# A change to a kernel

A Trainium2 kernel in raw Bass. Each change is traced through the code before it is run; then its result is given, and at the end why.

## The inputs

From the reference program:

~~~python
D_MODEL = 1024
BATCH = 1
SEQ = 256
DEPTH = 1
CONV_DIM = 512
CONV_WIDTH = 3
N_HEADS = 16
N_KV_HEADS = 4
HEAD_DIM = 64
GROUP = N_HEADS // N_KV_HEADS
CMP_LEN = 32
CMP_STRIDE = 16
CMP_HIDDEN = 256
SEL_LEN = 64
SEL_TOP = 16
WINDOW = 512
Q_BLOCK = 64
N_NSA_BRANCHES = 3
D_FF = -(-8 * D_MODEL // (3 * 256)) * 256
EPS = 1e-6
Q_COLS = N_HEADS * HEAD_DIM
KV_COLS = N_KV_HEADS * HEAD_DIM
IN_SIZES = (CONV_DIM, CONV_DIM, CONV_DIM, Q_COLS,
            KV_COLS, KV_COLS, KV_COLS, KV_COLS, KV_COLS, KV_COLS,
            N_NSA_BRANCHES * N_HEADS, D_MODEL, D_MODEL)
IN_COLS = sum(IN_SIZES)
MIX_WIDTH = D_MODEL
DA_HEADS = 4
DA_QK_DIM = 64
DA_V_DIM = 2 * DA_QK_DIM
DA_WIDTH = DA_HEADS * DA_V_DIM
GLA_HEADS = 4
GLA_V_DIM = 64
GLA_K_DIM = GLA_V_DIM // 2
GLA_WIDTH = GLA_HEADS * GLA_V_DIM
GLA_GATE_RANK = 16
GLA_GATE_NORM = 16.0
GLA_CHUNK = 64
POOL_WINDOWS = (2, 4, 8, 16)
POOL_GROUPS = 4
POOL_WIDTH = MIX_WIDTH - DA_WIDTH - GLA_WIDTH
DA_V_COLS = DA_WIDTH
def setup_inputs(seed=0):
    out = dict(first_inputs(seed))
    for name, value in second_inputs(seed + 1).items():
        if name != "x":
            out[name + "_2"] = value
    return out
def setup_inputs(seed=0):
    import zlib
    import numpy as np
    out = dict(_drawn_inputs(seed))
    spreads = {}
    factors = {'cmp_pos_k': 21.53, 'lambda_vecs_2': 4.532, 'gla_gate_b_2': 5.755}
    for name, (base, spread) in spreads.items():
        noise = np.random.default_rng([zlib.crc32(name.encode()), seed]).standard_normal(out[name].shape)
        drawn = base * np.exp(spread * noise) if base else spread * noise
        out[name] = jnp.asarray(drawn.astype(out[name].dtype))
    for name, factor in factors.items():
        out[name] = (out[name] * factor).astype(out[name].dtype)
    return out
~~~

## The kernel

This version passes the check below. Parts that the changes do not touch are left out, as marked.

~~~python
import math
import numpy as np
from contextlib import ExitStack
import concourse.bass as bass
from concourse import mybir
F32 = mybir.dt.float32
F32R = mybir.dt.float32r
I32 = mybir.dt.int32
BF16 = mybir.dt.bfloat16
ALU = mybir.AluOpType
ACT = mybir.ActivationFunctionType
AX = mybir.AxisListType
S = 256
DM = 1024
EPS = 1e-6
# ... lines 16 to 20 left out
LAM_INIT = 0.8 - 0.6 * math.exp(-0.3 * 0)
class Own:
    def __init__(self, e, sem):
        self.e, self.sem, self.n = e, sem, 0
    def step(self, instruction):
        instruction.then_inc(self.sem, 1)
        self.n += 1
    def wait(self):
        self.e.wait_ge(self.sem, self.n)
# ... lines 30 to 32 left out
    def take(self, n, sem, value):
        if n in self.until:
            self.e.wait_ge(*self.until[n])
        self.until[n] = (sem, value)
def flatten(v):
    return v.rearrange("p a b -> p (a b)")
def halves(h):
    return slice(512 * h, 512 * h + 512)
def program(nc, A, out):
    with ExitStack() as ctx:
        def sb(name, shape, dt=F32):
            return ctx.enter_context(nc.sbuf_tensor(name, shape, dt))
        def sem(name):
            return ctx.enter_context(nc.semaphore("s_" + name))
        X = sb("X", [128, 2, DM])
        TOK = sb("TOK", [128, 2, DM])
# ... lines 49 to 53 left out
        QT = sb("QT", [128, 2, 4, S])
        KT = sb("KT", [128, 2, 2, S])
        VV = sb("VV", [128, 2, 2, S])
        PR = sb("PR", [128, 2, 512])
        PT = sb("PT", [128, 2, 512])
        SGC = sb("SGC", [128, 8, S])
        SGA = sb("SGA", [128, 8, S])
        UP = sb("UP", [128, 2, 272])
        CG = sb("CG", [128, 2, S])
        TMP = sb("TMP", [128, 2, 512])
        ident = sb("ident", [128, 128])
# ... lines 65 to 68 left out
        VT = sb("VT", [128, 52])
# ... lines 70 to 75 left out
        SM = sb("SM", [128, 10, 16])
        NW = sb("NW", [128, 3, 32])
        ST = sb("ST", [128, 32])
# ... lines 79 to 81 left out
        ones = sb("ones", [128, 128])
        RR = sb("RR", [128, S])
# ... lines 84 to 90 stand in the diff
        BLOCKS = [AA[:, 12 + 4 * kv:16 + 4 * kv, :, :].rearrange("p c a n -> p (c a n)").rearrange("p (a n) -> p a n", a=2)
                  for kv in range(2)]
# ... lines 93 to 95 left out
        SCALED2 = [flatten(v[:, :, :]) for v in (PR, TMP)]
        SCRAP2 = flatten(PT[:, :, :])
        QK = flatten(SGC[:, :, :]).rearrange("p (t n) -> p t n", t=2)
        V2 = flatten(SGA[:, 0:4, :]).rearrange("p (t n) -> p t n", t=2)
        GQ, GK, LR, ONES = QT[:, 1, 0, :], QT[:, 1, 1, :], QT[:, 1, 2, :], QT[:, 1, 3, :]
        GV, GR = SGA[:, 4:6, :], SGA[:, 6:8, :]
        KT2 = KT[:, :, :, :].rearrange("p a b c -> p (a b c)").rearrange("p (h k) -> p h k", h=4)
        QT2 = VV[:, :, :, :].rearrange("p a b c -> p (a b c)").rearrange("p (h k) -> p h k", h=4)
        P2 = flatten(SGC[:, :, :]).rearrange("p (k m n) -> p k m n", k=2, m=2)
        G4 = flatten(PR[:, :, :]).rearrange("p (k n) -> p k n", k=4)
        E1, E2, LA, BB = G4[:, 0, :], G4[:, 1, :], G4[:, 2, :], G4[:, 3, :]
        KE, KEN = LA, CG[:, 0, :]
        STA = TMP[:, :, :].rearrange("p a (b n) -> p (a b) n", b=2)
        AT = TOK[:, :, 768:1024].rearrange("p t (h q) -> p h t q", h=4)
        GO = TOK[:, :, 512:768]
        GAIN = TMP[:, 0, :]
        MX = 8
# ... lines 113 to 115 left out
        gain_in = [sem("gain0_in"), sem("gain1_in")]
        rows_in, first_in, second_in = sem("rows_in"), sem("first_in"), sem("second_in")
# ... lines 118 to 128 stand in the diff
        turn_pe, turn_hi, turn_lo = sem("turn_pe"), sem("turn_hi"), sem("turn_lo")
        keys_pe, keys_sb = sem("keys_pe"), sem("keys_sb")
# ... lines 131 to 139 left out
        score_pe, masked_sb, most_sb, exp_sb = sem("score_pe"), sem("masked_sb"), sem("most_sb"), sem("exp_sb")
# ... lines 141 to 147 left out
        diag_sb, spread_pe, spread_sb = sem("diag_sb"), sem("spread_pe"), sem("spread_sb")
        fg_pe, fg_low, fg_sb, normed_sb, silu_sb = (sem(n) for n in ("fg_pe", "fg_low", "fg_sb", "normed_sb", "silu_sb"))
        fu_pe, fu_low, fu_sb, ff_sb, ff_hi, ff_lo = (sem(n) for n in ("fu_pe", "fu_low", "fu_sb", "ff_sb", "ff_hi", "ff_lo"))
        mean_sb, root_sb, factor2 = sem("mean_sb"), sem("root_sb"), sem("factor2")
        tm_pe, tm_sb, fm_pe, fm_sb = sem("tm_pe"), sem("tm_sb"), sem("fm_pe"), sem("fm_sb")
        lam_dve, lam_act, scales_sb = sem("lam_dve"), sem("lam_act"), sem("scales_sb")
        qk_sum = sem("qk_sum")
        qk_sq, qkn_sb, qkturn_pe, qkturn_sb = sem("qk_sq"), sem("qkn_sb"), sem("qkturn_pe"), sem("qkturn_sb")
        z_pe, z_dve, z_act, soft_act, scan_dve, decay_act = (sem(n) for n in ("z_pe", "z_dve", "z_act", "soft_act", "scan_dve", "decay_act"))
# ... lines 157 to 163 stand in the diff
        units = []
        def cols(w, c0, n, done, value):
            units.append((w.rearrange("(t p) n -> p t n", p=128)[:, :, c0:c0 + n], w.shape[0] // 128, n, done, value))
# ... lines 167 to 201 left out
        for i in range(4):
            cols(A["w_attn_out"][0], 256 * i, 256, mix_pe, 2 * i + 2)
        for i in range(4):
            wrows(A["w_o"][0], 2 * i, acc_pe, (4, 8, 14, 16)[i])
        ffn_units(A["w_gate"][0], A["w_up"][0], A["w_down"][0], 0, 16)
# ... lines 207 to 214 stand in the diff
        cols(w2in, 2320, 256, fm_pe, 5)
        cols(w2in, 1280, 256, tm_pe, 14)
        cols(w2in, 2064, 256, tm_pe, 16)
# ... lines 218 to 225 left out
        U_FILL, U_MIX, U_WO, U_FF1, U_TWO, U_OUT, U_FF2 = 13, 31, 35, 39, 72, 83, 87
# ... lines 227 to 235 left out
        SCORE, OB = [B[2], B[3], B[4]], B[7]
# ... lines 237 to 242 left out
        def view(ring, i):
            _, nk, n, _, _ = units[i]
            return ring[i % NSPL][:, 0:nk * n].rearrange("p (t n) -> p t n", t=nk)
        def pieces(ring, size, i, k):
            src, nk, n, _, _ = units[i]
# ... lines 248 to 259 left out
        def state_bank(c):
            return B[2 + c % 2][:, 128 * c - 128 * (c % 2):][:, 0:256]
        SECOND = [(0, 0, 4), (1, 0, 2), (1, 2, 2)]
        block = ctx.enter_context(nc.Block())
        @block.sync
        def _(e):
# ... lines 266 to 284 left out
            for h in range(2):
                for t in range(2):
                    e.wait_ge(resid, 12 + 2 * h + t + 1)
                    e.dma_start(out[0, t * 128:(t + 1) * 128, halves(h)], X[:, t, halves(h)]).then_inc(out_done, 16)
            e.wait_ge(out_done, 64)
        @block.gpsimd
        def _(e):
            def gain(i, src):
                e.dma_start(GB[:, i, :], src.partition_broadcast(128)).then_inc(gain_in[i], 16)
            e.memset(ones[:, :], 1.0).then_inc(setup, 1)
            e.memset(ident[:, :], 0.0).then_inc(setup, 1)
            e.wait_ge(setup, 2)
# ... lines 297 to 305 stand in the diff
            e.dma_start(VR[44:46, :], A["pool_scale_2"][0, :].rearrange("(c p) -> c p", p=128)).then_inc(rows_in, 16)
            e.dma_start(VR[46:47, :], A["gla_gate_b_2"]).then_inc(rows_in, 16)
            e.wait_ge(setup, HALF)
# ... lines 309 to 313 left out
            e.memset(identb[:, :], 0.0).then_inc(setup, 1)
            e.wait_ge(setup, 5)
# ... lines 316 to 333 left out
            for h in range(2):
                e.affine_select(out=gmask[h * 64:h * 64 + 64, :], in_=gmask[h * 64:h * 64 + 64, :], compare_op=ALU.is_ge,
                                fill=0.0, base=0, pattern=[[1, 64]], channel_multiplier=-1).then_inc(setup, 1)
            e.dma_start(OH[:, :], A["c_onehot"]).then_inc(first_in, 16)
            e.dma_start(CST[:, :], A["c_count"]).then_inc(second_in, 16)
            e.dma_start(REL[0:32, :], A["rel_bias_2"]).then_inc(first_in, 16)
            e.wait_ge(setup, GMASK)
            e.memset(REL[32:33, :], NEG).then_inc(setup, 1)
            e.dma_start(LV[:, :, :], A["lambda_vecs_2"][0].rearrange("a d -> (a d)").partition_broadcast(128)
                        .rearrange("p (a d) -> p a d", a=4)).then_inc(second_in, 16)
            e.dma_start(GW[:, :], A["gla_gate_w_2"][0]).then_inc(second_in, 16)
# ... lines 345 to 350 stand in the diff
            def gates(dst, first):
                for ch in range(8):
                    e.wait_ge(gate_tanh, first + ch + 1)
                    e.tensor_scalar(dst[:, ch, :], dst[:, ch, :], 0.5, 0.5, ALU.mult, ALU.add).then_inc(gate_sb, 1)
# ... lines 355 to 377 left out
            for h in range(2):
                for t in range(2):
                    e.wait_ge(resid, 4 + 2 * h + t + 1)
                    e.tensor_tensor(TOK[:, t, halves(h)], X[:, t, halves(h)], GB[:, 0, halves(h)], ALU.mult).then_inc(final_x, 1)
            root(3, ST[:, 6:8], ST[:, 4:6])
            root(4, ST[:, 26:28], ST[:, 24:26])
            e.wait_ge(root_sb, 3)
# ... lines 385 to 387 left out
            for t in range(2):
# ... lines 389 to 405 stand in the diff
            def shift_add(dst, src, s, lo):
                own.step(e.tensor_tensor(dst[:, lo:272], src[:, lo:272], src[:, lo - s:272 - s], ALU.add))
                own.wait()
            def mean(c, dst, low, high):
                for r, src in ((slice(0, 64), low), (slice(64, 128), high)):
# ... lines 411 to 433 stand in the diff
            for h in range(2):
                e.dma_start(X[:, 1, halves(h)], A["x"][0, 128:256, halves(h)]).then_inc(x_in[2 + h], 16)
            def hi(i, k=None):
                for k in (0, 1) if k is None else (k,):
                    if i == 0 and k == 0:
                        e.wait_ge(unit0_in, 16)
                    elif k == 0 or i == 0:
                        e.wait_ge(raw_in[i % NRAW], landed[i])
                        if i >= NSPL:
                            e.wait_ge(units[i - NSPL][3], units[i - NSPL][4])
                    e.activation(pieces(HI, NSPL, i, k), pieces(RAW, NRAW, i, k), ACT.Copy).then_inc(split_hi, 1)
# ... lines 445 to 621 left out
            def spread(n):
                e.wait_ge(spread_pe, n)
                e.activation(RR[:, :], B[7][:, 0:S], ACT.Copy).then_inc(spread_sb, 1)
# ... lines 625 to 684 left out
            hi(U_TWO + 2)
# ... lines 686 to 738 stand in the diff
                for m in range(2):
                    pm = P2[:, k, m, :].rearrange("p (j n) -> p j n", j=n)
                    e.wait_ge(d_most, 2 * i + m + 1)
                    for j in range(n):
                        col = n * m + j
                        x = e.activation(pm[:, j, :], pm[:, j, :], ACT.Exp, bias=SM[:, 3 * k + 2, col:col + 1],
                                         accum_out=SM[:, 3 * k, col:col + 1])
                x.then_inc(d_exp, 1)
            def second_turned(i):
                e.wait_ge(d_turn_pe, i + 1)
                if i == 2:
                    e.wait_ge(d_o_pe, 1)
                e.activation(PT[:, i % 2, :], B[(5, 5, 6)[i]][:, :], ACT.Copy).then_inc(d_turn_sb, 1)
            def second_squares(t):
                e.wait_ge(d_o_pe, (1, 3)[t])
                for h in range(4):
                    x = e.activation(TOK[:, t, 128 * h:128 * h + 128], B[(7, 4)[t]][:, 128 * h:128 * h + 128], ACT.Square,
                                     accum_out=SM[:, 6 + t, h:h + 1])
# ... lines 757 to 797 stand in the diff
            to_ffn(16, 8, 16)
            hi(U_FF2 + 1)
            own.step(e.activation(ST[:, 31:32], ones[:, 0:1], ACT.Silu))
            ffn(U_FF2, 22, 76, 3)
        @block.vector
        def _(e):
            own = Own(e, dve_step)
            def lo(i, k=None):
                for k in (0, 1) if k is None else (k,):
                    e.wait_ge(split_hi, 2 * i + k + 1)
                    e.tensor_tensor(pieces(LO, NSPL, i, k), pieces(RAW, NRAW, i, k), pieces(HI, NSPL, i, k),
                                    ALU.subtract).then_inc(split_lo, 1)
# ... lines 810 to 814 left out
            def rsqrt(dst, ms, n):
# ... lines 816 to 818 left out
                for i in range(3):
# ... lines 820 to 824 left out
                    last = e.scalar_tensor_tensor(dst if i == 2 else y, t, 1.5, y, ALU.add, ALU.mult)
# ... lines 826 to 1043 left out
            def factor(nsq, n):
                e.wait_ge(squares_sb, nsq)
                e.scalar_tensor_tensor(ST[:, 4:6], ST[:, 0:4:2], EPS, ST[:, 1:4:2], ALU.add, ALU.add).then_inc(mean_sb, 1)
                e.wait_ge(root_sb, n)
                diagonals(ST[:, 6:8])
# ... lines 1049 to 1088 left out
            factor(8, 2)
            ffn(U_FF1, 0, 1)
            e.wait_ge(gain2, 1)
# ... lines 1092 to 1097 stand in the diff
                own.wait()
                own.step(e.tensor_tensor(ST[:, 24:26], ST[:, 24:26], ST[:, 6:8], ALU.mult))
            own.wait()
            e.tensor_scalar(ST[:, 24:26], ST[:, 24:26], EPS, None, ALU.add).then_inc(mean_sb, 1)
            e.wait_ge(root_sb, 4)
            e.tensor_tensor(ST[:, 28:30], ST[:, 26:28], ST[:, 6:8], ALU.mult).then_inc(factor2, 1)
            e.wait_ge(factor2, 1)
            diagonals(ST[:, 28:30])
            lo(U_TWO + 2)
# ... lines 1107 to 1150 stand in the diff
                e.wait_ge(d_score_pe, i + 1)
                if i == 0:
                    e.wait_ge(bias_moved, 32)
                if i >= 2:
                    e.wait_ge(d_turn_pe, i - 1)
                for m in range(2):
                    pm = P2[:, k, m, :].rearrange("p (j n) -> p j n", j=n)
                    e.tensor_tensor(pm, B[2 + m][:, :].rearrange("p (j n) -> p j n", j=n), BI[:, h0:h0 + n, 256 - w:256],
                                    ALU.add).then_inc(d_bias, 1)
# ... lines 1160 to 1178 stand in the diff
            e.wait_ge(scan_ones, 2)
# ... lines 1180 to 1223 stand in the diff
                e.wait_ge(mturn_hi, n)
                e.scalar_tensor_tensor(dst, src, VT[:, col:col + 1], hi, ALU.mult, ALU.subtract).then_inc(mturn_lo, 1)
            def mixed_a(t, n):
                d = slice(128 * t, 128 * t + 128)
                mixed(n, B[5 + t][:, :].rearrange("p (c q) -> p c q", c=4), AH[:, MX:MX + 4, d], AL[:, MX:MX + 4, d], 49)
            second_norm(0)
            lo(U_OUT + 1)
# ... lines 1231 to 1249 stand in the diff
                                         ALU.mult))
            own.wait()
            e.wait_ge(gr_act, 1)
            e.tensor_tensor(GO, GO, GR, ALU.mult).then_inc(go_dve, 1)
            lo(U_OUT + 3)
            mixed(5, B[5][:, :].rearrange("p (c q) -> p c q", c=2), AH[:, MX + 4:MX + 6, :], AL[:, MX + 4:MX + 6, :], 50)
            lo(U_FF2)
# ... lines 1257 to 1263 stand in the diff
        def _(e):
            take = Banks(e).take
# ... lines 1266 to 1602 left out
            def spread(n, bank):
                e.wait_ge(diag_sb, 2 * n)
                take(bank, spread_sb, n)
                e.matmul(B[bank][:, 0:S], ones[:, :], PT[:, 0, 0:S], start=True, stop=True).then_inc(spread_pe, 1)
# ... lines 1607 to 1615 left out
            def token_major(i, n, banks):
                for t in range(2):
                    take(banks[t], tm_sb, n + t)
                    moving(i, 0, 256, B[banks[t]][:, 0:256], 0, t, t == 0).then_inc(tm_pe, 1)
            def feature_major(i, c, n, bank, p=128):
                take(bank, fm_sb, n)
                stationary(i, 128 * c, B[bank][:, 0:S], 0, c == 0).then_inc(fm_pe, 1)
            def second_scores(i):
                t, h0, n = SECOND[i]
                w = 128 * (t + 1)
                for m in range(2):
                    take(2 + m, d_bias, 2 * i + m + 1)
                for j in range(n):
                    for m in range(2):
                        r = slice(64 * m, 64 * m + 64)
                        x = e.matmul(B[2 + m][:, w * j:w * j + w], QT2[r, h0 + j, t * 128:t * 128 + 128],
                                     KT2[r, h0 + j, 0:w], start=True, stop=True)
                x.then_inc(d_score_pe, 1)
            def second_turn(i):
                bank = (5, 5, 6)[i]
# ... lines 1636 to 1640 left out
            def second_outputs(i):
                t, h0, n = SECOND[i]
                w, bank = 128 * (t + 1), (7, 4)[t]
# ... lines 1644 to 1653 left out
            def turn_a(t, low):
                e.wait_ge(d_o_sb, t + 1)
                take(5 + t, mturn_lo, low)
                for j in range(4):
                    x = e.transpose(B[5 + t][:, 128 * j:128 * j + 128], TOK[:, t, 128 * j:128 * j + 128], ident[:, :])
                x.then_inc(mturn_pe, 1)
            for t in range(2):
                moving(U_TWO, 0, 256, B[(1, 0)[t]][:, 0:256], 0, t, t == 0, when=(turn_lo, 14, 16) if t == 0 else None,
                       part=1).then_inc(tm_pe, 1)
# ... lines 1663 to 1687 stand in the diff
                take((0, 1, 5, 6)[h], gs_sb, h + 1)
            for c in range(4):
                r = slice(64 * (c % 2), 64 * (c % 2) + 64)
                for h in range(4):
                    k = slice(32 * h, 32 * h + 32)
# ... lines 1693 to 1710 stand in the diff
            take(3, state_sb, 2)
            for c in range(3):
                r = slice(64 * (c % 2), 64 * (c % 2) + 64)
# ... lines 1714 to 1721 stand in the diff
            for c in range(4):
                r = slice(64 * (c % 2), 64 * (c % 2) + 64)
                for h in range(4):
                    o = 256 * (c // 2) + 64 * h
# ... lines 1726 to 1751 stand in the diff
            products(U_OUT + 1, out_banks, MX, False, None)
            e.wait_ge(go_dve, 2)
            take(5, mturn_lo, 5)
# ... lines 1755 to 1795 left out
~~~

## The check

Each version is built for the chip and then run in the instruction-level simulator with its race detector on. The run must end, and the outputs must be finite and agree with the reference within bounds. A version can fail by a data race, a semaphore race, a deadlock, NaN or inf, wrong values, a read of memory that it has not written, or a refusal by the build. The simulator fills memory that was never written with NaN and refuses most reads of bytes that still belong to an earlier tile.

## Change 1, to the kernel above

~~~diff
--- before.py
+++ after.py
@@ -84,7 +84,8 @@
         LV = sb("LV", [128, 4, 64])
         GW = sb("GW", [16, 128])
         PW = sb("PW", [128, 2, 64])
-        ROOT = sb("ROOT", [128, 2])
+        ROOT = sb("ROOT", [128, 8])
+        hmask = sb("hmask", [128, 256])
         B = [ctx.enter_context(nc.psum_tensor(f"B{i}", [128, 512], F32)) for i in range(8)]
         bias_rows = nc.dram_tensor("bias_rows", (4, 128, ROW), F32, kind="Internal").ap()
         AH, AL = AA[:, :, 0, :], AA[:, :, 1, :]
@@ -118,11 +119,11 @@
         FIRST_IN, SECOND_IN = 80, 64
         bias_moved, out_done = sem("bias_moved"), sem("out_done")
         setup = sem("setup")
-        ONE, IDENT, HALF, IDENTB, MASKF, MASKC, KC0, VB0, UP0, GMASK, FAR = 1, 3, 4, 6, 8, 10, 11, 12, 13, 16, 17
+        ONE, IDENT, HALF, IDENTB, MASKF, MASKC, KC0, VB0, UP0, GMASK, FAR, HMASK = 1, 3, 4, 6, 8, 10, 11, 12, 13, 16, 17, 22
         gate_sb = sem("gate_sb")
         gain2, final_x, normal_x, pool_step = sem("gain2"), sem("final_x"), sem("normal_x"), sem("pool_step")
         states0, scan_ones, up_zero = sem("states0"), sem("scan_ones"), sem("up_zero")
-        second_scaled, pooled = sem("second_scaled"), sem("pooled")
+        pooled = sem("pooled")
         split_hi, split_lo = sem("split_hi"), sem("split_lo")
         squares_sb, scaled_sb, resid = sem("squares_sb"), sem("scaled_sb"), sem("resid")
         gain_pe, gained_sb, scaled_act = sem("gain_pe"), sem("gained_sb"), sem("scaled_act")
@@ -157,7 +158,7 @@
         gqk_sb, gs_pe, gs_sb, ke_pe, ke_sb = sem("gqk_sb"), sem("gs_pe"), sem("gs_sb"), sem("ke_pe"), sem("ke_sb")
         state_pe, state_sb, go_pe, go_act, go_dve = (sem(n) for n in ("state_pe", "state_sb", "go_pe", "go_act", "go_dve"))
         goq_act, gr_act = sem("goq_act"), sem("gr_act")
-        d_score_pe, d_bias, d_most, d_exp, d_rec, d_weight = (sem("d_" + n) for n in ("score_pe", "bias", "most", "exp", "rec", "weight"))
+        d_score_pe, d_bias, d_most, d_exp, d_weight = (sem("d_" + n) for n in ("score_pe", "bias", "most", "exp", "weight"))
         d_turn_pe, d_turn_sb, d_o_pe, d_o_sq, d_o_sb = (sem("d_" + n) for n in ("turn_pe", "turn_sb", "o_pe", "o_sq", "o_sb"))
         mturn_pe, mturn_hi, mturn_lo = sem("mturn_pe"), sem("mturn_hi"), sem("mturn_lo")
         dve_step, act_step = sem("dve_step"), sem("act_step")
@@ -207,8 +208,8 @@
         w2in = A["w_in_2"][0]
         for i, o in enumerate((0, 256, 512)):
             cols(w2in, o, 256, tm_pe, 2 * i + 2)
+        cols(w2in, 768, 256, tm_pe, 8)
         cols(w2in, 2048, 128, fm_pe, 1)
-        cols(w2in, 768, 256, tm_pe, 8)
         cols(w2in, 1536, 256, fm_pe, 3)
         cols(w2in, 1792, 256, tm_pe, 10)
         cols(w2in, 1024, 256, tm_pe, 12)
@@ -297,9 +298,9 @@
             e.affine_select(out=ident[:, :], in_=ident[:, :], compare_op=ALU.not_equal, fill=1.0, base=0,
                             pattern=[[-1, 128]], channel_multiplier=1).then_inc(setup, 1)
             e.memset(ROOT[:, :], -0.5).then_inc(setup, 1)
-            def root(n, dst, src):
+            def root(n, dst, src, k=2):
                 e.wait_ge(mean_sb, n)
-                e.tensor_tensor(dst, src, ROOT[:, :], ALU.pow).then_inc(root_sb, 1)
+                e.tensor_tensor(dst, src, ROOT[:, 0:k], ALU.pow).then_inc(root_sb, 1)
             e.dma_start(VR[0:12, :], A["conv_w"][0].rearrange("k (c p) -> (k c) p", p=128)).then_inc(rows_in, 16)
             e.dma_start(VR[12:28, :], A["cmp_pos_k"][0].rearrange("(l a) d -> l (a d)", a=2)).then_inc(rows_in, 16)
             e.dma_start(VR[28:44, :], A["cmp_pos_v"][0].rearrange("(l a) d -> l (a d)", a=2)).then_inc(rows_in, 16)
@@ -345,6 +346,12 @@
             e.dma_start(PW[:, :, :], A["pool_w_2"][0].rearrange("(c a) i o -> (a i) c o", a=2)).then_inc(second_in, 16)
             gain(0, A["g_final"])
             gain(1, A["g_ffn"][0, :])
+            e.wait_ge(setup, FAR)
+            e.memset(hmask[:, :], 0.0).then_inc(setup, 1)
+            e.wait_ge(setup, FAR + 1)
+            for h in range(4):
+                e.memset(hmask[32 * h:32 * h + 32, 64 * h:64 * h + 64], 1.0).then_inc(setup, 1)
+            e.wait_ge(setup, HMASK)
             e.wait_ge(rel_sb, 1)
             e.dma_start(bias_rows.rearrange("h r n -> h (r n)").rearrange("h (r n) -> h r n", n=ROW),
                         OH[0:4, :].unsqueeze(1).to_broadcast([4, 128, ROW])).then_inc(bias_moved, 16)
@@ -389,17 +396,11 @@
                 e.tensor_scalar(X[:, t, :], TOK[:, t, :], ST[:, 6 + t:7 + t], None, ALU.mult).then_inc(normal_x, 1)
             e.wait_ge(normal_x, 2)
             gain(0, A["ffn_norm_g_2"][0, :])
-            e.wait_ge(qk_sum, 2)
+            e.wait_ge(qk_sum, 4)
             e.memset(TMP[:, :, :], 0.0).then_inc(states0, 1)
             e.memset(ONES, 1.0).then_inc(scan_ones, 1)
             e.wait_ge(scan_ones, 1)
             e.memset(ONES[:, ::64], 0.0).then_inc(scan_ones, 1)
-            def second(i, t, n):
-                k, w = i % 2, 128 * (t + 1)
-                v = P2[:, k, 1, :].rearrange("p (j n) -> p j n", j=n)
-                e.wait_ge(d_rec, i + 1)
-                e.tensor_tensor(v, v, SM[:, 3 * k + 1, n:2 * n].unsqueeze(2).to_broadcast([128, n, w]),
-                                ALU.mult).then_inc(second_scaled, 1)
             bufs = [GB[:, 1, 272 * i:272 * i + 272] for i in range(3)]
             counts = CST[:, :].rearrange("p (c n) -> p c n", c=2)
             own = Own(e, pool_step)
@@ -411,23 +412,24 @@
                     own.step(e.tensor_tensor(dst[r, :], src[r, 16:272], counts[r, c, :], ALU.mult))
                 own.wait()
                 e.tensor_tensor(dst, dst, UP[:, c, 16:272], ALU.subtract).then_inc(pooled, 1)
-            second(0, 0, 4)
             e.wait_ge(conv_lo, 4)
             e.memset(UP[:, :, 0:16], 0.0).then_inc(up_zero, 1)
-            second(1, 1, 2)
             e.wait_ge(up_zero, 1)
-            e.wait_ge(fm_sb, 5)
+            e.wait_ge(fm_sb, 4)
             e.wait_ge(second_in, SECOND_IN)
             shift_add(bufs[0], UP[:, 0, :], 1, 1)
             shift_add(bufs[1], bufs[0], 2, 3)
             mean(0, CG[:, 1, :], bufs[0], bufs[1])
-            second(2, 1, 2)
+            e.wait_ge(fm_sb, 5)
             shift_add(bufs[0], UP[:, 1, :], 1, 1)
             shift_add(bufs[1], bufs[0], 2, 3)
             shift_add(bufs[2], bufs[1], 4, 7)
             shift_add(bufs[0], bufs[2], 8, 15)
             mean(1, bufs[1][:, 0:256], bufs[2], bufs[0])
-            root(5, ST[:, 6:8], ST[:, 4:6])
+            for t in range(2):
+                root(5 + t, SM[:, 6 + t, 8:12], SM[:, 6 + t, 0:4], 4)
+            root(7, NW[:, 2, 8:16], NW[:, 2, 0:8], 8)
+            root(8, ST[:, 6:8], ST[:, 4:6])
         @block.scalar
         def _(e):
             own = Own(e, act_step)
@@ -686,53 +688,53 @@
             def token_major(n, bank, dst, t):
                 e.wait_ge(tm_pe, n)
                 e.activation(dst, bank[:, 0:256], ACT.Copy, scale=ST[:, 28 + t:29 + t]).then_inc(tm_sb, 1)
-            e.wait_ge(factor2, 1)
-            for n, (bank, i, t) in enumerate(((1, 0, 0), (0, 0, 1), (2, 1, 0), (3, 1, 1))):
-                token_major(n + 1, B[bank], QK[:, t, 256 * i:256 * i + 256], t)
-                if n == 1:
-                    hi(U_TWO + 3)
-            for i, banks in ((2, (4, 1)), (3, (2, 3))):
-                if i == 2:
-                    hi(U_TWO + 4)
-                if i == 3:
-                    spread(2)
-                    hi(U_TWO + 5)
+            def qk_squares(part):
                 for t in range(2):
-                    if i == 3:
-                        hi(U_TWO + 6, t)
+                    e.wait_ge(tm_sb, 4 * part + 3 + t)
+                    c = halves(part)
+                    e.activation(SCALED2[t][:, c], QK[:, t, c], ACT.Square, scale=0.125).then_inc(qk_sq, 1)
+            def qk_turned(part, dst, col):
+                for t in range(2):
+                    e.wait_ge(qkturn_pe, 2 * part + t + 1)
+                    e.activation(dst[:, :, t * 128:t * 128 + 128], B[5 + t][:, :].rearrange("p (h q) -> p h q", h=4),
+                                 ACT.Copy, scale=VT[:, col:col + 1]).then_inc(qkturn_sb, 1)
+            def qk(i, banks):
+                for t in range(2):
                     token_major(2 * i + t + 1, B[banks[t]], QK[:, t, 256 * i:256 * i + 256], t)
             e.wait_ge(lam_dve, 1)
             e.activation(ST[:, 10:12], ST[:, 8:10], ACT.Exp).then_inc(lam_act, 1)
-            for t in range(2):
-                e.wait_ge(tm_sb, 7 + t)
-                e.activation(SCALED2[t], QK[:, t, :], ACT.Square, scale=0.125).then_inc(qk_sq, 1)
+            e.wait_ge(factor2, 1)
+            qk(0, (1, 0))
+            hi(U_TWO + 3)
+            qk(1, (2, 3))
+            qk_squares(0)
+            hi(U_TWO + 4)
+            qk(2, (4, 1))
+            spread(2)
+            hi(U_TWO + 5)
+            qk(3, (2, 3))
+            qk_squares(1)
+            hi(U_TWO + 6, 0)
+            e.wait_ge(scales_sb, 1)
+            qk_turned(0, QT2, 47)
+            hi(U_TWO + 6, 1)
             hi(U_TWO + 7)
-            hi(U_TWO + 8)
-            for t in range(2):
-                token_major(9 + t, B[t], GV[:, t, :], t)
-            e.wait_ge(scales_sb, 1)
-            for t in range(2):
-                for part, dst, col in ((0, QT2, 47), (1, KT2, 48)):
-                    e.wait_ge(qkturn_pe, 2 * t + part + 1)
-                    e.activation(dst[:, :, t * 128:t * 128 + 128], B[5 + part][:, :].rearrange("p (h q) -> p h q", h=4),
-                                 ACT.Copy, scale=VT[:, col:col + 1]).then_inc(qkturn_sb, 1)
+            qk_turned(1, KT2, 48)
             bias = VT[:, 46:47]
             e.wait_ge(z_dve, 1)
-            e.activation(E1, B[4][:, 0:S], ACT.Abs, bias=bias).then_inc(z_act, 1)
+            e.activation(E1, B[1][:, 0:S], ACT.Abs, bias=bias).then_inc(z_act, 1)
             e.wait_ge(z_act, 1)
             own.step(e.activation(E1, E1, ACT.Exp, scale=-1.0))
             own.wait()
             e.activation(E2, E1, ACT.Ln, bias=1.0).then_inc(soft_act, 1)
-            e.wait_ge(scan_dve, 1)
-            e.activation(E1, BB, ACT.Exp, scale=1.0 / 16).then_inc(decay_act, 1)
-            e.activation(E2, BB, ACT.Exp, scale=-1.0 / 16).then_inc(decay_act, 1)
-            e.wait_ge(scan_dve, 2)
-            for c in range(4):
-                e.activation(KE[:, 64 * c:64 * c + 64], BB[:, 64 * c:64 * c + 64], ACT.Exp, bias=ST[:, 16 + c:17 + c],
-                             scale=-1.0 / 16).then_inc(decay_act, 1)
-            hi(U_TWO + 9)
-            for t in range(2):
-                token_major(11 + t, B[(7, 4)[t]], V2[:, t, 0:256], t)
+            def decays():
+                e.wait_ge(scan_dve, 1)
+                e.activation(E1, BB, ACT.Exp, scale=1.0 / 16).then_inc(decay_act, 1)
+                e.activation(E2, BB, ACT.Exp, scale=-1.0 / 16).then_inc(decay_act, 1)
+                e.wait_ge(scan_dve, 2)
+                for c in range(4):
+                    e.activation(KE[:, 64 * c:64 * c + 64], BB[:, 64 * c:64 * c + 64], ACT.Exp, bias=ST[:, 16 + c:17 + c],
+                                 scale=-1.0 / 16).then_inc(decay_act, 1)
             def second_exponents(i):
                 t, _, n = SECOND[i]
                 k, w = i % 2, 128 * (t + 1)
@@ -757,41 +759,49 @@
                 x.then_inc(d_o_sq, 1)
             def mixed(n, pe, src, dst, col):
                 e.wait_ge(mturn_pe, pe)
-                if n == 1:
+                if n == 3:
                     e.wait_ge(scales_sb, 2)
                 e.activation(dst, src, ACT.Copy, scale=VT[:, col:col + 1]).then_inc(mturn_hi, 1)
             def mixed_a(t, n, pe):
                 mixed(n, pe, B[5 + t][:, :].rearrange("p (c q) -> p c q", c=4), AH[:, MX:MX + 4, 128 * t:128 * t + 128], 49)
             second_exponents(0)
-            hi(U_TWO + 10)
+            for t in range(2):
+                token_major(9 + t, B[t], GV[:, t, :], t)
+            decays()
+            hi(U_TWO + 8)
             second_exponents(1)
+            hi(U_TWO + 9)
+            for t in range(2):
+                token_major(11 + t, B[(7, 4)[t]], V2[:, t, 0:256], t)
             second_turned(0)
+            hi(U_TWO + 10, 0)
+            second_exponents(2)
+            hi(U_TWO + 10, 1)
             e.wait_ge(ke_pe, 1)
             e.activation(KEN, B[6][:, 0:256], ACT.Copy).then_inc(ke_sb, 1)
-            hi(U_TWO + 11)
+            second_turned(1)
+            hi(U_OUT)
             for t in range(2):
                 token_major(13 + t, B[(7, 4)[t]], V2[:, t, 256:512], t)
-            second_exponents(2)
-            second_turned(1)
+            e.wait_ge(go_pe, 1)
+            e.activation(GO, B[0][:, :].rearrange("p (t n) -> p t n", t=2), ACT.Copy).then_inc(go_act, 1)
+            second_turned(2)
             second_squares(0)
             hi(U_OUT + 1)
-            for t in range(2):
-                token_major(15 + t, B[t], GR[:, t, :], t)
-            second_turned(2)
-            e.wait_ge(go_pe, 1)
-            e.activation(GO, B[0][:, :].rearrange("p (t n) -> p t n", t=2), ACT.Copy).then_inc(go_act, 1)
-            mixed_a(0, 1, 1)
+            token_major(15, B[2], GR[:, 0, :], 0)
+            second_squares(1)
+            e.wait_ge(go_dve, 1)
+            e.activation(PR[:, 0, :].rearrange("p (t n) -> p t n", t=2), GO, ACT.Square, scale=0.125).then_inc(goq_act, 1)
+            token_major(16, B[3], GR[:, 1, :], 1)
             for c in range(2):
                 if c == 1:
-                    e.wait_ge(mturn_lo, 2)
-                mixed(2 + c, 2, B[0][:, 256 * c:256 * c + 256], AH[:, MX + 6 + c, :], 44 + c)
-            second_squares(1)
+                    e.wait_ge(mturn_lo, 1)
+                mixed(1 + c, 1, B[6][:, 256 * c:256 * c + 256], AH[:, MX + 6 + c, :], 44 + c)
+            mixed_a(0, 3, 2)
             hi(U_OUT + 2)
-            mixed_a(1, 4, 3)
-            e.wait_ge(go_dve, 1)
-            e.activation(PR[:, 0, :].rearrange("p (t n) -> p t n", t=2), GO, ACT.Square, scale=0.125).then_inc(goq_act, 1)
             e.wait_ge(tm_sb, 16)
             e.activation(GR, GR, ACT.Silu).then_inc(gr_act, 1)
+            mixed_a(1, 4, 3)
             hi(U_OUT + 3)
             mixed(5, 4, B[5][:, :].rearrange("p (c q) -> p c q", c=2), AH[:, MX + 4:MX + 6, :], 50)
             hi(U_FF2)
@@ -1092,6 +1102,11 @@
             last_pair(acc_banks, 52, 4, SCALED2, G2, 12, U_TWO + 1, ST[:, 6:8])
             e.wait_ge(squares_sb, 16)
             e.scalar_tensor_tensor(ST[:, 4:6], ST[:, 0:4:2], EPS, ST[:, 1:4:2], ALU.add, ALU.add).then_inc(mean_sb, 1)
+            lp = CG[:, 0, 0:128].rearrange("p (a d) -> p a d", a=2)
+            e.wait_ge(second_in, SECOND_IN)
+            own.step(e.tensor_tensor(lp, LV[:, 0:4:2, :], LV[:, 1:4:2, :], ALU.mult))
+            own.wait()
+            e.tensor_reduce(ST[:, 8:10], lp, AX.X, ALU.add).then_inc(lam_dve, 1)
             own.step(e.tensor_tensor(ST[:, 24:26], ST[:, 20:24:2], ST[:, 21:24:2], ALU.add))
             e.wait_ge(root_sb, 3)
             for _ in range(2):
@@ -1107,44 +1122,42 @@
             def feature_major(n, bank, dst, p=128, scale=1.0):
                 e.wait_ge(fm_pe, n)
                 e.scalar_tensor_tensor(dst, bank[0:p, 0:S], scale, RR[0:p, :], ALU.mult, ALU.mult).then_inc(fm_sb, 1)
+            sm, rs = flatten(SM[:, 6:8, :]), flatten(SM[:, 8:10, :])
+            def qk_norm(part):
+                c = slice(16 * part, 16 * part + 16)
+                for t in range(2):
+                    e.wait_ge(qk_sq, 2 * part + t + 1)
+                    e.tensor_reduce(sm[:, 16 * part + 8 * t:16 * part + 8 * t + 8],
+                                    SCALED2[t][:, halves(part)].rearrange("p (g d) -> p g d", g=8), AX.X,
+                                    ALU.add).then_inc(qk_sum, 1)
+                e.wait_ge(qk_sum, 2 * part + 2)
+                own.step(e.tensor_scalar(sm[:, c], sm[:, c], EPS, None, ALU.add))
+                own.step(rsqrt(rs[:, c], sm[:, c], 16))
+                own.wait()
+                for t in range(2):
+                    g8 = QK[:, t, halves(part)].rearrange("p (g d) -> p g d", g=8)
+                    f = rs[:, 16 * part + 8 * t:16 * part + 8 * t + 8]
+                    e.tensor_tensor(g8, g8, f.unsqueeze(2).to_broadcast([128, 8, 64]), ALU.mult).then_inc(qkn_sb, 1)
             lo(U_TWO + 3)
-            lo(U_TWO + 4)
-            lo(U_TWO + 5, 0)
-            e.wait_ge(spread_sb, 2)
-            feature_major(1, B[0], LR[0:16, :], p=16)
-            lo(U_TWO + 5, 1)
-            lo(U_TWO + 6)
-            lp = CG[:, 0, 0:128].rearrange("p (a d) -> p a d", a=2)
-            e.wait_ge(second_in, SECOND_IN)
-            own.step(e.tensor_tensor(lp, LV[:, 0:4:2, :], LV[:, 1:4:2, :], ALU.mult))
-            own.wait()
-            e.tensor_reduce(ST[:, 8:10], lp, AX.X, ALU.add).then_inc(lam_dve, 1)
             e.wait_ge(lam_act, 1)
             own.step(e.tensor_tensor(ST[:, 12:13], ST[:, 10:11], ST[:, 11:12], ALU.subtract))
             own.wait()
             own.step(e.tensor_scalar(ST[:, 13:14], ST[:, 12:13], LAM_INIT, -1.0, ALU.add, ALU.mult))
             e.tensor_scalar(VT[:, 47:48], VT[:, 47:48], 0.125, None, ALU.mult).then_inc(scales_sb, 1)
-            e.tensor_scalar(VT[:, 49:50], VT[:, 49:50], 1.0 - LAM_INIT, None, ALU.mult).then_inc(scales_sb, 1)
-            sm, rs = flatten(SM[:, 6:8, :]), flatten(SM[:, 8:10, :])
-            for t in range(2):
-                e.wait_ge(qk_sq, t + 1)
-                e.tensor_reduce(sm[:, 16 * t:16 * t + 16], SCALED2[t].rearrange("p (g d) -> p g d", g=16), AX.X,
-                                ALU.add).then_inc(qk_sum, 1)
-            e.wait_ge(qk_sum, 2)
-            own.step(e.tensor_scalar(sm, sm, EPS, None, ALU.add))
-            own.step(rsqrt(rs, sm, 32))
-            own.wait()
-            for t in range(2):
-                g16 = QK[:, t, :].rearrange("p (g d) -> p g d", g=16)
-                e.tensor_tensor(g16, g16, rs[:, 16 * t:16 * t + 16].unsqueeze(2).to_broadcast([128, 16, 64]),
-                                ALU.mult).then_inc(qkn_sb, 1)
-            lo(U_TWO + 7, 0)
+            e.tensor_scalar(VT[:, 49:50], VT[:, 49:50], (1.0 - LAM_INIT) * math.sqrt(128.0), None,
+                            ALU.mult).then_inc(scales_sb, 1)
+            qk_norm(0)
+            lo(U_TWO + 4)
+            lo(U_TWO + 5)
+            qk_norm(1)
+            e.wait_ge(spread_sb, 2)
+            feature_major(1, B[0], LR[0:16, :], p=16)
+            lo(U_TWO + 6, 0)
             feature_major(2, B[4], GQ, scale=32 ** -0.5)
-            lo(U_TWO + 7, 1)
+            e.wait_ge(z_pe, 1)
+            e.tensor_scalar(LA, B[1][:, 0:S], VT[:, 46:47], 0.0, ALU.add, ALU.min).then_inc(z_dve, 1)
+            lo(U_TWO + 6, 1)
             feature_major(3, B[7], GK)
-            lo(U_TWO + 8)
-            e.wait_ge(z_pe, 1)
-            e.tensor_scalar(LA, B[4][:, 0:S], VT[:, 46:47], 0.0, ALU.add, ALU.min).then_inc(z_dve, 1)
             def second_most(i):
                 t, h0, n = SECOND[i]
                 k, w = i % 2, 128 * (t + 1)
@@ -1160,19 +1173,21 @@
                     e.wait_ge(d_bias, 2 * i + m + 1)
                     e.tensor_reduce(SM[:, 3 * k + 2, n * m:n * m + n], pm, AX.X, ALU.max, negate=True).then_inc(d_most, 1)
             def second_weights(i):
-                t, _, n = SECOND[i]
+                t, h0, n = SECOND[i]
                 k, w = i % 2, 128 * (t + 1)
                 v = [P2[:, k, m, :].rearrange("p (j n) -> p j n", j=n) for m in range(2)]
-                rd = SM[:, 3 * k + 1, 0:2 * n]
+                d0, d1, cf = SM[:, 3 * k, 0:n], SM[:, 3 * k, n:2 * n], SM[:, 3 * k + 1, 0:n]
                 e.wait_ge(d_exp, i + 1)
-                own.step(e.reciprocal(rd, SM[:, 3 * k, 0:2 * n]))
+                own.step(e.reciprocal(cf, d1))
+                own.step(e.scalar_tensor_tensor(SM[:, 6 + t, 4 + h0:4 + h0 + n], d0, 128 * EPS, d0, ALU.mult, ALU.mult))
                 own.wait()
-                e.tensor_scalar(rd[:, n:2 * n], rd[:, n:2 * n], ST[:, 13:14], None, ALU.mult).then_inc(d_rec, 1)
-                own.step(e.tensor_tensor(v[0], v[0], rd[:, 0:n].unsqueeze(2).to_broadcast([128, n, w]), ALU.mult))
+                own.step(e.scalar_tensor_tensor(cf, d0, ST[:, 13:14], cf, ALU.mult, ALU.mult))
                 own.wait()
-                e.wait_ge(second_scaled, i + 1)
-                e.tensor_tensor(v[0], v[0], v[1], ALU.add).then_inc(d_weight, 1)
+                for j in range(n):
+                    x = e.scalar_tensor_tensor(v[0][:, j, :], v[1][:, j, :], cf[:, j:j + 1], v[0][:, j, :], ALU.mult, ALU.add)
+                x.then_inc(d_weight, 1)
             second_most(0)
+            lo(U_TWO + 7)
             e.wait_ge(soft_act, 1)
             own.step(e.tensor_tensor(LA, LA, E2, ALU.subtract))
             own.wait()
@@ -1180,44 +1195,45 @@
             e.tensor_tensor_scan(BB, ONES, LA, 0.0, ALU.mult, ALU.add).then_inc(scan_dve, 1)
             e.wait_ge(scan_dve, 1)
             e.tensor_scalar(ST[:, 16:20], BB[:, 63::64], 1.0 / 16, None, ALU.mult).then_inc(scan_dve, 1)
+            second_weights(0)
             e.wait_ge(decay_act, 6)
             e.wait_ge(fm_sb, 3)
             e.tensor_tensor(KE, KE, GK, ALU.mult).then_inc(gqk_sb, 1)
             e.tensor_tensor(GQ, GQ, E1, ALU.mult).then_inc(gqk_sb, 1)
             e.tensor_tensor(GK, GK, E2, ALU.mult).then_inc(gqk_sb, 1)
-            lo(U_TWO + 9)
+            second_most(1)
+            lo(U_TWO + 8)
             e.wait_ge(gs_pe, 1)
             e.wait_ge(setup, GMASK)
             for h in range(4):
                 e.tensor_tensor(AT[:, h], B[(0, 1, 5, 6)[h]][:, 0:128].rearrange("p (t q) -> p t q", t=2),
                                 gmask[:, :].unsqueeze(1).to_broadcast([128, 2, 64]), ALU.mult).then_inc(gs_sb, 1)
-            second_weights(0)
-            second_most(1)
+            second_weights(1)
+            lo(U_TWO + 9)
+            second_most(2)
             for c in range(2):
-                lo(U_TWO + 10, c)
                 feature_major(4 + c, B[c], UP[:, c, 16:272])
-            second_weights(1)
-            second_most(2)
-            lo(U_TWO + 11)
             second_weights(2)
+            lo(U_TWO + 10)
             e.wait_ge(state_pe, 1)
             e.wait_ge(states0, 1)
-            for c in range(3):
-                b = state_bank(c)
-                if c > 0:
-                    e.wait_ge(state_sb, c)
-                for h in range(4):
-                    k, d = slice(32 * h, 32 * h + 32), slice(64 * h, 64 * h + 64)
-                    x = e.scalar_tensor_tensor(STA[k, c + 1, d], STA[k, c, d], E1[k, 64 * c + 63:64 * c + 64], b[k, d],
-                                               ALU.mult, ALU.add)
-                x.then_inc(state_sb, 1)
+            e.wait_ge(setup, HMASK)
+            e.tensor_tensor(STA[:, 1, :], state_bank(0), hmask[:, :], ALU.mult).then_inc(state_sb, 1)
+            for c in (1, 2):
+                e.wait_ge(state_sb, c)
+                e.scalar_tensor_tensor(STA[:, c + 1, :], STA[:, c, :], E1[:, 64 * c + 63:64 * c + 64], state_bank(c), ALU.mult,
+                                       ALU.add).then_inc(state_sb, 1)
+            e.wait_ge(state_sb, 3)
+            e.tensor_tensor(STA[:, 2:4, :], STA[:, 2:4, :], hmask[:, :].unsqueeze(1).to_broadcast([128, 2, 256]),
+                            ALU.mult).then_inc(state_sb, 1)
+            lo(U_OUT)
             def second_norm(t):
                 o, b = TOK[:, t, 0:512].rearrange("p (h d) -> p h d", h=4), B[(7, 4)[t]]
                 sm, rs = SM[:, 6 + t, 0:4], SM[:, 6 + t, 8:12]
                 e.wait_ge(d_o_sq, t + 1)
-                own.step(e.tensor_scalar(sm, sm, 1.0 / 128, EPS, ALU.mult, ALU.add))
-                own.step(rsqrt(rs, sm, 4))
                 own.wait()
+                e.tensor_tensor(sm, sm, SM[:, 6 + t, 4:8], ALU.add).then_inc(mean_sb, 1)
+                e.wait_ge(root_sb, 5 + t)
                 e.tensor_tensor(o, b[:, :].rearrange("p (h d) -> p h d", h=4), rs.unsqueeze(2).to_broadcast([128, 4, 128]),
                                 ALU.mult).then_inc(d_o_sb, 1)
             def mixed(n, src, hi, dst, col):
@@ -1231,19 +1247,18 @@
             e.wait_ge(go_act, 1)
             e.wait_ge(go_pe, 2)
             e.tensor_tensor(GO, B[1][:, :].rearrange("p (t n) -> p t n", t=2), GO, ALU.add).then_inc(go_dve, 1)
-            mixed_a(0, 1)
+            second_norm(1)
             for c in range(2):
-                mixed(2 + c, B[0][:, 256 * c:256 * c + 256], AH[:, MX + 6 + c, :], AL[:, MX + 6 + c, :], 44 + c)
-            second_norm(1)
+                mixed(1 + c, B[6][:, 256 * c:256 * c + 256], AH[:, MX + 6 + c, :], AL[:, MX + 6 + c, :], 44 + c)
+            mixed_a(0, 3)
             lo(U_OUT + 2)
             mixed_a(1, 4)
             sm, rs = NW[:, 2, 0:8], NW[:, 2, 8:16]
             e.wait_ge(goq_act, 1)
             own.step(e.tensor_reduce(sm, PR[:, 0, :].rearrange("p (a d) -> p a d", d=64), AX.X, ALU.add))
             own.wait()
-            own.step(e.tensor_scalar(sm, sm, EPS, None, ALU.add))
-            own.step(rsqrt(rs, sm, 8))
-            own.wait()
+            e.tensor_scalar(sm, sm, EPS, None, ALU.add).then_inc(mean_sb, 1)
+            e.wait_ge(root_sb, 7)
             g8 = GO.rearrange("p t (h d) -> p t h d", h=4)
             for t in range(2):
                 own.step(e.tensor_tensor(g8[:, t], g8[:, t], rs[:, 4 * t:4 * t + 4].unsqueeze(2).to_broadcast([128, 4, 64]),
@@ -1257,7 +1272,7 @@
             e.wait_ge(gain_in[0], 32)
             last_pair([[B[0], B[1]], [B[2], B[3]]], 68, 8, [TOK[:, t, :] for t in range(2)], GB[:, 0, :], 16)
             lo(U_FF2 + 1)
-            factor(20, 5)
+            factor(20, 8)
             ffn(U_FF2, 22, 3)
             last_pair(acc_banks, 112, 12, None, None, 0, factor=ST[:, 6:8])
         @block.tensor
@@ -1663,25 +1678,28 @@
             token_major(U_TWO + 1, 3, (2, 3))
             token_major(U_TWO + 2, 5, (4, 1))
             spread(2, 7)
-            feature_major(U_TWO + 3, 0, 1, 0)
-            token_major(U_TWO + 4, 7, (2, 3))
-            feature_major(U_TWO + 5, 0, 2, 4)
-            feature_major(U_TWO + 5, 1, 3, 7)
-            token_major(U_TWO + 6, 9, (0, 1))
-            for t in range(2):
-                e.wait_ge(qkn_sb, t + 1)
-                for part in range(2):
-                    take(5 + part, qkturn_sb, 2 * t + part + 1)
+            token_major(U_TWO + 3, 7, (2, 3))
+            def qk_turn(part):
+                for t in range(2):
+                    e.wait_ge(qkn_sb, 2 * part + t + 1)
+                    take(5 + t, qkturn_sb, 2 * part + t + 1)
                     for h in range(4):
                         o = 512 * part + 128 * h
-                        x = e.transpose(B[5 + part][:, 128 * h:128 * h + 128], QK[:, t, o:o + 128], ident[:, :])
+                        x = e.transpose(B[5 + t][:, 128 * h:128 * h + 128], QK[:, t, o:o + 128], ident[:, :])
                     x.then_inc(qkturn_pe, 1)
+            qk_turn(0)
+            feature_major(U_TWO + 4, 0, 1, 0)
+            feature_major(U_TWO + 5, 0, 2, 4)
             e.wait_ge(second_in, SECOND_IN)
             e.wait_ge(fm_sb, 1)
-            take(4, z_act, 1)
-            e.matmul(B[4][:, 0:S], GW[:, :], LR[0:16, :], start=True, stop=True).then_inc(z_pe, 1)
+            take(1, z_act, 1)
+            e.matmul(B[1][:, 0:S], GW[:, :], LR[0:16, :], start=True, stop=True).then_inc(z_pe, 1)
+            qk_turn(1)
+            feature_major(U_TWO + 5, 1, 3, 7)
             e.wait_ge(qkturn_sb, 4)
             second_scores(0)
+            token_major(U_TWO + 6, 9, (0, 1))
+            second_scores(1)
             token_major(U_TWO + 7, 11, (7, 4))
             e.wait_ge(gqk_sb, 3)
             for h in range(4):
@@ -1693,18 +1711,14 @@
                     x = e.matmul(B[(0, 1, 5, 6)[h]][r, 64 * (c // 2):64 * (c // 2) + 64], GK[k, 64 * c:64 * c + 64],
                                  GQ[k, 64 * c:64 * c + 64], start=True, stop=True, tile_position=(32 * h, 64 * (c % 2)))
             x.then_inc(gs_pe, 1)
-            second_scores(1)
-            for c in range(2):
-                feature_major(U_TWO + 8, c, 4 + c, c)
+            second_scores(2)
+            feature_major(U_TWO + 8, 0, 4, 0)
             second_turn(0)
-            second_scores(2)
+            feature_major(U_TWO + 8, 1, 5, 1)
             take(6, ke_sb, 1)
             for t in range(2):
                 x = e.transpose(B[6][:, 128 * t:128 * t + 128], KE[:, 128 * t:128 * t + 128], ident[:, :])
             x.then_inc(ke_pe, 1)
-            token_major(U_TWO + 9, 13, (7, 4))
-            e.wait_ge(tm_sb, 14)
-            second_outputs(0)
             second_turn(1)
             e.wait_ge(ke_sb, 1)
             take(2, state_sb, 3)
@@ -1714,8 +1728,7 @@
                 x = e.matmul(state_bank(c), KEN[r, 128 * (c // 2):128 * (c // 2) + 128], GV[r, c // 2, :], start=True,
                              stop=True)
             x.then_inc(state_pe, 1)
-            token_major(U_TWO + 10, 15, (0, 1))
-            second_outputs(1)
+            token_major(U_TWO + 9, 13, (7, 4))
             second_turn(2)
             e.wait_ge(gs_sb, 4)
             take(0, go_act, 1)
@@ -1726,26 +1739,34 @@
                     x = e.matmul(B[0][r, o:o + 64], AT[r, h, c // 2, :], GV[r, c // 2, 64 * h:64 * h + 64], start=True,
                                  stop=True)
             x.then_inc(go_pe, 1)
-            e.wait_ge(state_sb, 3)
+            e.wait_ge(tm_sb, 14)
+            second_outputs(0)
+            second_outputs(1)
+            def gate_rows(t):
+                take(2 + t, tm_sb, 15 + t)
+                moving(U_TWO + 10, 0, 256, B[2 + t][:, 0:256], 0, t, t == 0).then_inc(tm_pe, 1)
+            gate_rows(0)
+            second_outputs(2)
+            e.wait_ge(state_sb, 4)
             take(1, go_dve, 1)
             for c in range(4):
                 r = slice(64 * (c % 2), 64 * (c % 2) + 64)
                 x = e.matmul(B[1][r, 256 * (c // 2):256 * (c // 2) + 256], GQ[:, 64 * c:64 * c + 64], STA[:, c, :],
                              start=True, stop=True)
             x.then_inc(go_pe, 1)
-            turn_a(0, 1)
+            gate_rows(1)
             e.wait_ge(pooled, 2)
             e.wait_ge(second_in, SECOND_IN)
-            take(0, mturn_lo, 3)
+            take(6, mturn_lo, 2)
             for c, mean in enumerate((CG[:, 1, :], GB[:, 1, 272:528])):
                 for g in range(2):
                     r = slice(64 * g, 64 * g + 64)
-                    x = e.matmul(B[0][r, 256 * c:256 * c + 256], PW[r, c, :], mean[r, :], start=True, stop=True,
+                    x = e.matmul(B[6][r, 256 * c:256 * c + 256], PW[r, c, :], mean[r, :], start=True, stop=True,
                                  tile_position=(64 * g, 64 * g))
             x.then_inc(mturn_pe, 1)
-            second_outputs(2)
+            turn_a(0, 3)
             out_banks = [[0, 1], [2, 3]]
-            e.wait_ge(mturn_lo, 3)
+            e.wait_ge(mturn_lo, 2)
             products(U_OUT, out_banks, MX + 6, True, 8)
             turn_a(1, 4)
             e.wait_ge(mturn_lo, 4)
~~~

### Trace

1. Hunks in order:
- `ROOT` grows to 8 columns and `hmask` [128,256] is new.
- `HMASK`=22 is added; `second_scaled` and `d_rec` are dropped.
- Unit 768 now precedes unit 2048.
- `root` gains `k`. Pool fills hmask.
- Pool waits `qk_sum` 4, loses `second`, splits its `fm_sb` wait into 4 and 5, and runs roots 5 to 8.
- ACT: Q/K squares and turns go by part, z moves to B[1], `decays` and the turns are reordered, and the pooled mix becomes n=1,2 on B[6].
- DVE: lambda moves earlier, `qk_norm(part)` appears, weights use one coefficient, states are masked, norms use Pool roots, and `factor(20, 8)`.
- PE: matching reorder plus `gate_rows`.

2. Setup counts. The REL memset makes `setup` 17. The hmask memset makes 18, and the four block memsets make 22 = `HMASK`. Pool waits `FAR + 1` before the blocks, so zeros land first. Blocks start at partitions 0, 32, 64, 96. DVE waits `HMASK` before reading.

3. Units: U_TWO+3 is 768 with done tm_pe 8, and +4 is 2048 with fm_pe 1. PE issues `token_major(U_TWO + 3, 7, (2, 3))`, giving 7 and 8, then `feature_major(U_TWO + 4, 0, 1, 0)`, giving 1. Units +5 (fm 3), +6 (tm 10), +7 (12), +8 (fm 5), +9 (14) and +10 (16) all agree. U_OUT = 83 = U_TWO+11, so `hi(U_OUT)` is the old `hi(U_TWO + 11)`.

4. Q/K norm. Does a square overwrite live data in PR or TMP? ACT waits tm_sb 3 and 4, which follow PE's projection matmuls, queued after the turns that read the scaled rows. Part 0 fills columns 0:512. sm columns are 16*part+8*t, matching `c`. Pool's `TMP` memset waits `qk_sum` 4, after the last reduce. LA is in PR columns 512:768; DVE writes it after `wait_ge(qk_sum, 4)`. E1 is in 0:256; ACT writes it after `z_dve` 1, later still.

5. Turns: `take(5 + t, qkturn_sb, 2 * part + t + 1)` gives B5:1, B6:2, B5:3, B6:4. ACT reads B[5+t] in that order. QT2 gets part 0 with col 47 after `scales_sb` 1. P2 aliases QK in SGC, but `second_scores(0)` waits `qkturn_sb` 4, so all QK reads precede `second_most(0)`.

6. Bank 1 for z: its take waits tm_sb 6. DVE reads, then ACT after `z_dve`; `take(1, z_act, 1)` holds `token_major(U_TWO + 6, 9, (0, 1))`. There is no two-engine overlap.

7. Lambda: `lp` waits `second_in` 64, which is four DMAs (CST, LV, GW, PW). The ACT Exp waits `lam_dve`, and DVE waits `lam_act` only after `lo(U_TWO + 3)`, whose `hi` follows that Exp. KEN reuses CG[:, 0] much later.

8. Weights. Old result o; new result o' = v0 + v1*cf with cf = -lambda*d0/d1, so o' = d0*o. The normalised value is o'*sqrt(128)/sqrt(sum o'^2 + 128*EPS*d0^2). The code adds `128 * EPS` times d0 squared and scales VT col 49 by `math.sqrt(128.0)`. Columns written: i=0 4:8 of row 6; i=1 4:6 and i=2 6:8 of row 7. Could `second_exponents(2)` overwrite d0 in row 0? It waits d_most 5, issued after the own.wait that follows the last d0 read of `second_weights(0)`. The cf chain has own.wait at each read-after-write. `rs` uses row 6+t columns 8:12, disjoint from these.

9. Col 49 is first used at n=3, and `if n == 3: e.wait_ge(scales_sb, 2)` matches.

10. States: STA1 = bank*mask; STA2 = STA1*decay + full bank; STA3 likewise; `STA[:, 2:4, :]` is then masked. Decay is per partition, so masking afterwards gives the same values inside the blocks. Waits are 1, 2, 3; PE waits 4. Banks: B2 is held to `state_sb` 3 (c=2) and B3 to 2 (c=1). Each instruction has at most one PSUM input. STA0 comes from `states0`.

11. Roots: mean_sb 3 and 4 are old; `second_norm` gives 5 and 6, the GO norm 7, `factor` 8. Pool runs root(5), root(6), root(7), root(8) in that order. Pool reaches root(5) after fm_sb 5, which DVE produces before `second_norm(0)`. Operands are SBUF only. There is no cycle.

12. Deadlock, middle stretch. DVE `second_weights(0)` needs d_exp 1: ACT issues it after z, whose `z_dve` precedes. `decays` needs scan_dve, issued before `second_weights(0)`. PE gs needs gqk 3; B0 and B1 need tm_sb 9 and 10, issued before `decays`. `second_most(1)` needs d_score_pe 2, ahead of gs on PE. `second_most(2)` needs d_turn_pe 1 and d_score_pe 3; PE needs d_bias 3 and 4 and `lo(U_TWO + 8)`, all earlier on DVE. `second_exponents(2)` then feeds `second_weights(2)`.

13. Late stretch. `second_turned(2)` rewrites PT[:, 0] after d_o_pe 1. PE has `second_turn(2)` first, then the GO matmul, then tm_sb 14, then outputs(0). ACT issues tokens 13 and 14 and `go_act` before `second_turned(2)`. `hi(U_OUT + 1)` may wait on a ring slot; NSPL is not printed. With two slots it needs tm_pe 16, which PE reaches through `state_sb` 4, fm_sb 5 and d_turn_sb 3, none of them behind that `hi`.

14. B6 afterwards: d_turn_sb 3, then `take(6, mturn_lo, 2)`, then `turn_a(1, 4)` waits mturn_lo 2. B5: `turn_a(0, 3)`, then 5. ACT's second half waits `mturn_lo` 1, so ACT and DVE never share B6. `mturn_pe` gives pool 1, a(0) 2, a(1) 3, matching the ACT arguments. Do products find B0 to B3 free? ACT read B0, B2 and B3 before `mixed(1)`; DVE read B1 before its own; PE waits `mturn_lo` 2.

15. Pooling without `second`: buf 0 waits fm_sb 4, UP[:, 1] waits 5. The UP memset touches only columns 0:16, and its `conv_lo` wait stays. The goq square writes E1/E2 only after `go_dve` 1, which follows state_sb 4 through go_pe 2.

16. SBUF growth is 1048 bytes per partition; the total cannot be formed because allocations are left out. No fault was found. The riskiest new access is the unmasked STA recurrence read by PE, closed by `e.wait_ge(state_sb, 4)`; next is the PT reuse, closed by `d_o_pe` 1. The version is expected to pass.

Verdict before the run: it passes the check (chance of passing: 85 in 100).

### Result

The version passed the check. It also gave the right result on a Trainium2 chip.

## Why change 1 passed

A near version failed with a data race:

~~~text
RaceCondition: Serialization hazard (Pool instruction with Q7 core 0 writing SBUF partitions 32-47 then Pool instruction with Q7 core 2 writing SBUF partitions 32-47): the earlier instruction is Pool instruction #49 and engine Pool is only synchronized with Pool instructions through #47 when the current instruction issues; two Q7 cores both reading, or both writing, the same 16 SBUF partitions at the same time can corrupt data and hang the Pool engine (seen on trn2 hardware). Make the Pool engine wait for the earlier instruction's completion before it issues the current one.
Earlier instruction:
[cut]
~~~

From that version to this one:

~~~diff
--- before.py
+++ after.py
@@ -352,4 +352,5 @@
             for h in range(4):
                 e.memset(hmask[32 * h:32 * h + 32, 64 * h:64 * h + 64], 1.0).then_inc(setup, 1)
+            e.wait_ge(setup, HMASK)
             e.wait_ge(rel_sb, 1)
             e.dma_start(bias_rows.rearrange("h r n -> h (r n)").rearrange("h (r n) -> h r n", n=ROW),
~~~

The easiest place to break was Pool's own queue around `hmask`. The four `memset(hmask[32 * h:32 * h + 32, ...])` calls start at partitions 0, 32, 64 and 96, and Q7 cores are counted from the operand's start. At start 32, core 0 writes partitions 32-47; a Pool instruction starting at 0 gives those partitions to core 2. The message states the rule: two cores must not write (or both read) the same 16 partitions at once, so Pool must wait for the earlier completion. The GPSIMD skill page adds that consecutive Pool instructions are no barrier between cores.

Before the blocks, `e.wait_ge(setup, FAR + 1)` orders the full-height zero fill. The blocks need no wait between themselves, since their partitions are disjoint. After them, `e.wait_ge(setup, HMASK)` (17 + 1 + 4 = 22) makes all four complete.

The near version lacked only that line. Its message says instruction #49 was unwaited, with Pool synchronized through #47. That fits #47 as the zero fill and #49 as the block at partition 32. The message as printed does not name the pair; the later one is likely the first full-height `tensor_scalar` in `gates`, whose `gate_tanh` wait does not wait for the memsets. DVE's own `HMASK` wait comes later and orders nothing on Pool.

The trace in hindsight. The forecast was right. Step 2 came nearest: it counted `setup` to 22 and noted the start partitions 0, 32, 64 and 96, but tested only that zeros land first and that DVE waits before reading. It never cited Pool's own `e.wait_ge(setup, HMASK)` after the blocks, and step 16 ranked the STA recurrence and PT reuse as riskiest instead. The rest recounts correctly: `mean_sb` 5 to 8, `tm_pe` 8 to 16, `mturn_lo` 1 to 5, 1048 bytes of growth.

Step 13 rested on a guess of two slots, as NSPL is not printed, and step 16 left the space total open; the pass settles that this kernel fits and ends.

To carry over. When a change adds Pool instructions on partial partition ranges that do not start at 0, check that Pool itself waits for their completion, by a wait or an explicit drain, before its next instruction that assigns the same 16 partitions to another Q7 core with both reading, or both writing, them; a consumer's wait on another engine does not by itself do this.
